# A change to a kernel

A Trainium2 kernel in Tile. Each change is traced through the code before it is run; then its result is given, and at the end why.

## The inputs

From the reference program:

~~~python
D_MODEL = 1024
BATCH = 1
SEQ = 256
DEPTH = 2
GRID_W = 64
CTX_LEN = 256
EPS = 1e-6
MIX_WIDTH = 1024
GMLP_CHUNK = 128
GMLP_GROUPS = 4
GMLP_GROUP_DIM = 128
GMLP_WIDTH = GMLP_GROUPS * GMLP_GROUP_DIM
HGRN_HEADS = 4
HGRN_EXPAND = 128
HGRN_HEAD_V = 128
HGRN_WIDTH = HGRN_HEADS * HGRN_HEAD_V
EVEN_IN = 2 * GMLP_WIDTH + 5 * HGRN_WIDTH
GDN_HEADS = 4
GDN_HEAD_DIM = 128
GDN_WIDTH = GDN_HEADS * GDN_HEAD_DIM
GDN_CONV = 5
MLA_HEADS = 8
MLA_NOPE = 64
MLA_ROPE = 32
MLA_V = 64
MLA_Q_RANK = 256
MLA_KV_RANK = 128
MLA_WIDTH = MLA_HEADS * MLA_V
MLA_SCALE = (MLA_NOPE + MLA_ROPE) ** -0.5
ODD_IN = 4 * GDN_WIDTH + 4 * GDN_HEADS + MLA_Q_RANK + MLA_KV_RANK + MLA_ROPE
ROPE_THETA = 10000.0
ATTN_BLOCK = 128
SCAN_CHUNK = 64
N_GROUPS = 4
EXPERTS_PER_GROUP = 8
N_EXPERTS = N_GROUPS * EXPERTS_PER_GROUP
TOP_K = 2
EXPERT_FF = 512
MOE_BLOCK = 256
kernel_name = 'hybrid_gmlp_hgrn2_gdn_mla_hmoe_trunk'
~~~

The reference program's inputs, by name, type and shape:

~~~text
x: float32 [1, 256, 1024]
c: float32 [1, 1024]
ctx: float32 [1, 256, 1024]
c_ctx: float32 [1024]
ada_w: float32 [2, 1024, 6144]
ada_b: float32 [2, 6144]
norm_mix_w: float32 [2, 1024]
norm_ffn_w: float32 [2, 1024]
even_w_in: float32 [1, 1024, 3584]
even_w_out: float32 [1, 1024, 1024]
gmlp_norm_w: float32 [1, 512]
gmlp_ws: float32 [1, 4, 128, 128]
gmlp_bs: float32 [1, 4, 128]
hgrn_lb_logits: float32 [2, 3, 512]
hgrn_norm_w: float32 [1, 512]
odd_w_in: float32 [1, 1024, 2480]
odd_w_out: float32 [1, 1024, 1024]
gdn_conv_w: float32 [1, 5, 1536]
gdn_a_log: float32 [1, 2, 4]
gdn_dt_bias: float32 [1, 2, 4]
gdn_norm_w: float32 [1, 128]
mla_q_norm_w: float32 [1, 256]
mla_wq_up: float32 [1, 256, 768]
mla_kv_norm_w: float32 [1, 128]
mla_wkv_up: float32 [1, 128, 1024]
mla_qk_norm_q: float32 [1, 96]
mla_qk_norm_k: float32 [1, 96]
router_group_w: float32 [2, 1024, 4]
router_group_b: float32 [2, 4]
router_expert_w: float32 [2, 1024, 32]
router_expert_b: float32 [2, 32]
moe_w_gate: float32 [2, 32, 1024, 512]
moe_w_up: float32 [2, 32, 1024, 512]
moe_w_down: float32 [2, 32, 512, 1024]
~~~

## The kernel

This version passes the check below. Parts that the changes do not touch are left out, as marked.

~~~python
from contextlib import ExitStack
import numpy as np
import concourse.bass as bass
import concourse.tile as tile
from concourse import mybir
from concourse.bass import ds
import concourse._compat as _compat
def _warn_once_fixed(msg, *args, **kwargs):
    kwargs.pop("level", None)
    pass
_compat.warn_once_per_call_stack = _warn_once_fixed
_compat.log.warn_once_per_call_stack = _warn_once_fixed
# ... lines 13 to 15 left out
except Exception:
    pass
# ... lines 18 to 21 left out
I32 = mybir.dt.int32
U8 = mybir.dt.uint8
AF = mybir.ActivationFunctionType
OP = mybir.AluOpType
AX = mybir.AxisListType
PSUM = bass.MemoryType.PSUM
D = 1024
NE = 32
FF = 512
CAP = 64
GRP = 4
# ... lines 33 to 38 stand in the diff
    return ap.bitcast(F32)
def interleave(gens, others):
    gens, others = list(gens), list(others)
    while gens:
        gens = [g for g in gens if next(g, 0) is None]
        others = [g for g in others if next(g, 0) is None]
class Trunk:
    def __init__(self, tc, ins, out, nw=12):
        self.tc = tc
        self.nc = tc.nc
        self.ins = ins
# ... lines 50 to 56 left out
    def consts(self, pool):
# ... lines 58 to 61 left out
        self.ident = pool.tile([128, 128], F32, name="c_ident")
        nc.vector.tensor_scalar(self.ident, it, 0.0, None, op0=OP.is_equal)
# ... lines 64 to 68 left out
        self.slotrow = pool.tile([128, GRP, CAP], F32, name="c_srow")
        nc.gpsimd.iota(self.slotrow, pattern=[[0, GRP], [1, CAP]], base=1, channel_multiplier=0,
                       allow_small_or_imprecise_dtypes=True)
        self.slotp = pool.tile([128, 1], F32, name="c_slotp")
# ... lines 73 to 87 left out
    def wload(self, src, shape):
        w = self.wpool.tile([128, 2048], F32, name="w")
        v = w
        if len(shape) == 3:
            v = w[:, 0:shape[1] * shape[2]].rearrange("p (a b) -> p a b", a=shape[1])
        self.nc.sync.dma_start(v, src)
        return v
    def split(self, src):
        nc = self.nc
        hi = self.whpool.tile([128, 1024], F32R, name="wh", bufs=2)
        n = src.shape[1] * src.shape[2]
        lo = self.whpool.tile([128, 1024], F32R, name="wl", bufs=2)
        hv, lv = [x[:, 0:n].rearrange("p (a b) -> p a b", a=src.shape[1]) for x in (hi, lo)]
        nc.scalar.activation(hv, src, AF.Copy)
        self.lo_eng[0].tensor_tensor(lv, src, f32(hv), op=OP.subtract)
        self.lo_eng = self.lo_eng[1:] + self.lo_eng[:1]
        return hv, lv
    def mm3(self, ps, a, b, start, stop):
        mm = self.nc.tensor.matmul
        mm(ps, a[0], b[0], start=start, stop=False)
        mm(ps, a[0], b[1], start=False, stop=False)
        mm(ps, a[1], b[0], start=False, stop=stop)
    def eload(self, src, shape):
        n = len(self.epools)
        p, name = self.epools[self.ecount % n]
        self.ecount += 1
# ... lines 114 to 139 stand in the diff
        nc = self.nc
        g4, e32 = lg[:, t, 0:4], lg[:, t, 4:36].rearrange("p (g e) -> p g e", g=4)
        mg = pool.tile([128, 1], F32, name="r_mg", bufs=2)
        nc.vector.tensor_reduce(mg, g4, axis=AX.X, op=OP.max)
        a = e32[:, :, :, None].to_broadcast([128, 4, 8, 8])
        b = e32[:, :, None, :].to_broadcast([128, 4, 8, 8])
        gt = pool.tile([128, 4, 8, 8], F32, name="r_gt", bufs=2)
        eq = pool.tile([128, 4, 8, 8], F32, name="r_eq", bufs=2)
        nc.vector.tensor_tensor(eq, b, a, op=OP.is_equal)
        sg = pool.tile([128, 4], F32, name="r_sg", bufs=2)
        nc.vector.scalar_tensor_tensor(sg, g4, mg, self.desc[:, 4:8], op0=OP.is_equal, op1=OP.mult)
        nc.vector.tensor_tensor(gt, b, a, op=OP.is_gt)
        rg = pool.tile([128, 1], F32, name="r_rg", bufs=2)
        nc.vector.tensor_reduce(rg, sg, axis=AX.X, op=OP.max)
        nc.vector.tensor_tensor(eq, eq, self.tie[:, None].to_broadcast([128, 4, 8, 8]), op=OP.mult)
        nc.vector.tensor_scalar(ohg[:, t], sg, rg, None, op0=OP.is_equal)
        nc.vector.tensor_add(gt, gt, eq)
        nc.vector.tensor_reduce(rank[:, t], gt, axis=AX.X, op=OP.add)
        nc.vector.scalar_tensor_tensor(selb[:, t].rearrange("p (g e) -> p g e", g=4), rank[:, t], 1.5,
                                       ohg[:, t, :, None].to_broadcast([128, 4, 8]), op0=OP.is_lt, op1=OP.mult)
        for i, tt in enumerate(before):
            nc.tensor.matmul(pr[:, 32 * t:32 * t + 32], self.ones_bf, selb[:, tt], start=(i == 0), stop=False)
        nc.tensor.matmul(pr[:, 32 * t:32 * t + 32], self.tri_bf, selb[:, t], start=not before, stop=True)
    def route_end(self, NT, lg, ohg, rank, selb, pr, keep, pool, psum):
        nc = self.nc
        pos, whl, counts, posT = keep
# ... lines 166 to 168 left out
        nc.vector.scalar_tensor_tensor(pos, pr[:, 0:NT * 32].rearrange("p (t e) -> p t e", t=NT), 1.0, selb, op0=OP.add,
                                       op1=OP.mult)
        nc.vector.tensor_copy(counts, cnt)
        ptp = psum.tile([128, 512], F32, name="mx", bufs=2)
# ... lines 173 to 175 left out
    def route_weights(self, NT, lg, ohg, rank, whl, pool):
# ... lines 177 to 179 left out
        tmp = pool.tile([128, 512], F32, name="tm", bufs=2)
        parts = [tmp[:, 32 * NT * k:32 * NT * (k + 1)].rearrange("p (t g e) -> p t g e", t=NT, g=4) for k in range(4)]
        oh, m = [], []
        for k in range(2):
            o = parts[k]
            for t in range(NT):
                nc.vector.scalar_tensor_tensor(o[:, t], rank[:, t], float(k), ohg[:, t, :, None].to_broadcast([128, 4, 8]),
                                               op0=OP.is_equal, op1=OP.mult)
            v = parts[2 + k]
            nc.vector.tensor_tensor(v, o, e32, op=OP.mult)
            x = pool.tile([128, NT], F32, name=f"r_m{k}")
            nc.vector.tensor_reduce(x, v.rearrange("p t g e -> p t (g e)"), axis=AX.X, op=OP.add)
            oh.append(o)
            m.append(x)
# ... lines 194 to 197 left out
        nc.vector.tensor_tensor(eg, g4, mg[:, :, None].to_broadcast([128, NT, 4]), op=OP.subtract)
# ... lines 199 to 203 left out
        nc.vector.tensor_reduce(pg, eg, axis=AX.X, op=OP.add)
        nc.vector.scalar_tensor_tensor(pg, d, 1.0, pg, op0=OP.add, op1=OP.mult)
        nc.vector.reciprocal(pg, pg)
        w2 = pool.tile([128, NT], F32, name="r_w2")
        nc.vector.tensor_mul(w2, pg, d)
        wt, wt2 = parts[2:]
        nc.vector.tensor_tensor(wt, oh[0], pg[:, :, None, None].to_broadcast(sh), op=OP.mult)
        nc.vector.tensor_tensor(wt2, oh[1], w2[:, :, None, None].to_broadcast(sh), op=OP.mult)
        nc.vector.tensor_add(wt, wt, wt2)
# ... lines 213 to 347 stand in the diff
        nc.vector.tensor_reduce(v, f32(S).rearrange("p (s t) -> p s t", s=2), axis=AX.X, op=OP.add)
        m = self.mp.tile([128, 8, GRP * CAP], F32, name="xT", bufs=2)
        m = m.rearrange("p c n -> p (c n)")[:, :D]
        nc.scalar.activation(m, mx5[0], AF.Copy, scale=v[:, 0:1])
# ... lines 352 to 399 stand in the diff
        self.overflow(l, NT, h2h, h2l, pos, whl, ov, first, x_sb, mx5)
    def overflow_list(self, NT, counts, pool):
        nc = self.nc
        KB = NT * 128 // CAP
        thr = pool.tile([128, KB], F32, name="ov_thr")
        nc.gpsimd.iota(thr, pattern=[[CAP, KB]], base=CAP, channel_multiplier=0, allow_small_or_imprecise_dtypes=True)
        cmp = pool.tile([128, 512], F32, name="tm", bufs=2)[:, :32 * KB].rearrange("p (e k) -> p e k", k=KB)
        nc.vector.tensor_tensor(cmp, counts[:, :, None].to_broadcast([128, 32, KB]),
                                thr[:, None, :].to_broadcast([128, 32, KB]), op=OP.is_gt)
        ext = pool.tile([128, 32], F32, name="ov_ext")
        nc.vector.tensor_reduce(ext, cmp, axis=AX.X, op=OP.add)
        tot = pool.tile([128, 1], F32, name="ov_tot")
        nc.vector.tensor_reduce(tot, ext, axis=AX.X, op=OP.add)
        nxi = pool.tile([128, 1], I32, name="ov_nxi")
        nc.vector.tensor_copy(nxi, tot)
        return ext, nxi
    def running_sum(self, ext, pool):
        nc = self.nc
        cum = ext
        for s in (1, 2, 4, 8, 16):
            c2 = pool.tile([128, 32], F32, name="ov_cum2", bufs=2)
            nc.vector.tensor_copy(c2[:, 0:s], cum[:, 0:s])
            nc.vector.tensor_add(c2[:, s:], cum[:, s:], cum[:, :32 - s])
            cum = c2
        return cum
    def overflow_block(self, i, NT, ext, cum, pos, whl, pool, out):
        nc = self.nc
        oh = pool.tile([128, 32], F32, name="ov_oh", bufs=2)
        be = pool.tile([128, 2], F32, name="ov_be", bufs=2)
        jk = pool.tile([128, NT, 32], F32, name="ov_jk", bufs=2)
        ei, px, wx = out
        nc.vector.tensor_scalar(oh, cum, float(i), None, op0=OP.is_le)
        nc.vector.tensor_reduce(be[:, 0:1], oh, axis=AX.X, op=OP.add)
        nc.vector.tensor_mul(oh, oh, ext)
        nc.vector.tensor_reduce(be[:, 1:2], oh, axis=AX.X, op=OP.add)
        nc.vector.tensor_scalar(be[:, 1:2], be[:, 1:2], -float(CAP), float(CAP * (i + 1)), op0=OP.mult, op1=OP.add)
        nc.vector.tensor_scalar(ei, be[:, 0:1], 31.0, None, op0=OP.min)
        nc.vector.tensor_scalar(oh, self.erow, be[:, 0:1], None, op0=OP.is_equal)
        ohb = oh[:, None, :].to_broadcast([128, NT, 32])
        nc.vector.tensor_tensor(jk, pos, ohb, op=OP.mult)
        nc.vector.tensor_reduce(px, jk, axis=AX.X, op=OP.add)
        nc.vector.tensor_scalar(px, px, be[:, 1:2], None, op0=OP.subtract)
# ... lines 442 to 464 stand in the diff
        MAXB = 2 * NT * 128 // CAP
        n_blk = nc.values_load(nxi[0:1, 0:1], min_val=0, max_val=MAXB)
        with tc.If(n_blk > first):
            cum = self.running_sum(ext, mp)
            ei = mp.tile([128, MAXB], I32, name="ov_ei")
            px = mp.tile([128, NT, MAXB], F32, name="ov_px")
            wx = mp.tile([128, NT, 2, MAXB], F32, name="ov_wx")
            for i in range(first, MAXB):
                self.overflow_block(i, NT, ext, cum, pos, whl, mp, (ei[:, i:i + 1], px[:, :, i], wx[:, :, :, i]))
            with tc.For_i(first, n_blk, 1) as i:
                e = nc.sync.value_load(ei[0:1, ds(i, 1)], min_val=0, max_val=31)
                W, = self.load_experts(l, [e])
                pc = mp.tile([128, NT], F32, name="ov_pc")
# ... lines 478 to 484 stand in the diff
        nc.gpsimd.tensor_tensor(out, out, self.mhalf[:, 0:1].to_broadcast(list(out.shape)), op=OP.pow)
    def early(self, pool, psum):
        nc = self.nc
        w8 = self.w8
        pw = psum.tile([128, 32], F32, name="ada", bufs=1)
        nc.tensor.transpose(pw, w8, self.ident[0:32, 0:32])
        self.mixw = pool.tile([128, 2, 8], F32, name="k_mixw")
        nc.vector.tensor_copy(self.mixw.rearrange("p l c -> p (l c)"), pw[:, 0:16])
        self.mixb = pool.tile([128, 2, 8], F32, name="k_mixb")
        nc.vector.tensor_copy(self.mixb[:, 0], pw[:, 16:24])
        nc.vector.tensor_scalar_add(self.mixb[:, 1], pw[:, 24:32], 1.0)
        self.m0 = pool.tile([128, 2, 2, 8], F32, name="k_m0")
        self.tri = []
        for n, op in (("U", OP.is_ge), ("L", OP.is_le), ("Us", OP.is_gt), ("Ls", OP.is_lt)):
            t = pool.tile([128, 128], F32R, name="o_" + n)
            nc.vector.tensor_scalar(t, self.iota, 0.0, None, op0=op)
            self.tri.append(t)
# ... lines 502 to 510 left out
        nc.vector.tensor_scalar(self.bm[:, 1], self.bm[:, 1], bp, None, op0=OP.is_equal)
    def ada_dma(self, l, n, c):
        r = slice(2048 * n, 2048 * n + 2048)
# ... lines 514 to 523 left out
        ps = psum.tile([128, 128], F32, name="ada", bufs=1)
# ... lines 525 to 532 left out
        pt = psum.tile([128, 2, 2, 32], F32, name="ada", bufs=1)
# ... lines 534 to 545 left out
        ps = self.ada_ps
# ... lines 547 to 556 left out
    def cond_consts(self, pool):
        nc = self.nc
        cc = pool.tile([128, 2, 8], F32, name="k_cc")
# ... lines 560 to 571 left out
    def colvecs(self, ada, m_shift, m_scale, norm_w, pool, name, ns):
        nc = self.nc
        B = pool.tile([128, ns, 8], F32, name=name + "B")
        A = pool.tile([128, ns, 8], F32, name=name + "A")
# ... lines 576 to 586 left out
    def ffn_mods(self, l, NS, ada, dram, pool, psum):
        nc = self.nc
        A, B = self.ffc[l] = self.colvecs(ada, 3, 4, self.ins["norm_ffn_w"][l], pool, f"f{l}", NS)
# ... lines 590 to 594 left out
        R = 16 * NS
        ps = psum.tile([128, 512], F32, name="ada", bufs=1)
# ... lines 597 to 610 left out
    def norm_T(self, xt, hT, pool, ptile, mods, ahead, inplace=False):
        nc = self.nc
        NS = len(xt) // 2
# ... lines 614 to 629 left out
        def chunk(c2):
            A, B = mods(c2)
# ... lines 632 to 649 left out
    def mix_mods(self, l, r, pool, psum):
        nc = self.nc
        pt = psum.tile([128, 4, 4, 32], F32, name="ada", bufs=1)
        for c in range(4):
            nc.tensor.transpose(pt[:, c].rearrange("p j s -> p (j s)"), r[:, c * 128:(c + 1) * 128], self.ident)
        pt = pt.rearrange("p c j s -> p j c s")
        w = self.mixw[:, l]
        A = pool.tile([128, 2, 8], F32, name=f"mA{l}")
        B = pool.tile([128, 2, 8], F32, name=f"mB{l}")
# ... lines 659 to 666 left out
        self.M, self.Ml, self.C, self.Cl = [], [], [], []
# ... lines 668 to 707 left out
    def win_dma(self, wv, c0, n=512):
        return [self.wload(wv[:, 4 * h:4 * h + 4, c0:c0 + n], [128, 4, n]) for h in range(2)]
    def proj_blocks(self, hT, W, tiles, acc, n=512, fill=None, before=None):
        ps = {}
# ... lines 712 to 725 left out
    def proj_T(self, hT, W, acc, T, fill=None):
        ps = {}
# ... lines 728 to 750 left out
        ps = psum.tile([128, 512], F32, name="mx", bufs=2)
# ... lines 752 to 758 left out
    def cat_transpose(self, src, dst, psum, bufs=2, name="mx"):
        nc = self.nc
        pt = psum.tile([128, 4, 128], F32, name=name, bufs=bufs)
# ... lines 762 to 766 left out
        pt = psum.tile([128, 4, 128], F32, name=name, bufs=bufs)
# ... lines 768 to 775 left out
    def hgrn(self, qT, kk, lfh, lfl, V, sgw, recT, ylast, pool, epool, psum):
# ... lines 777 to 815 left out
                ps = psum.tile([128, 4, 128], F32, name="mx", bufs=2)
# ... lines 817 to 864 left out
        def outp(t, y=None):
            O = psum.tile([128, 4, 128], F32, name="o", bufs=1)
# ... lines 867 to 873 left out
            last = y is not None
# ... lines 875 to 896 left out
        def head(t, first=False):
# ... lines 898 to 916 left out
    def even_mixer(self, ada, cat, S, fill, mods):
        nc, tc, ins = self.nc, self.tc, self.ins
        NT = 4
        mixT = self.mixT
        with tc.tile_pool(reuse_waits="tile", name="ev", bufs=1) as keep:
# ... lines 922 to 927 left out
            with tc.tile_pool(reuse_waits="tile", name="evh", bufs=1) as hTp, \
                    tc.tile_pool(reuse_waits="tile", name="evps", bufs=1, space=PSUM) as psum, ExitStack() as pst:
# ... lines 930 to 934 left out
                with self.xst:
                    xp, xt = self.xin
                    chunk = self.norm_T(xt, hT, xp, lambda i: psum.tile([128, 2, 256], F32, name="mx", bufs=2), mods, 2, True)
                    pz = self.proj_blocks(hT, S["z0"], range(NT), acc, before=chunk)
                    ws = xp.tile([128, 4, 128], F32, name="ws_in")
                    nc.sync.dma_start(ws, ins["gmlp_ws"][0].rearrange("g p q -> p g q"))
                    pw = psum.tile([128, 4, 128], F32, name="mx", bufs=2)
# ... lines 942 to 946 left out
                    pb = psum.tile([128, 4, 128], F32, name="mx", bufs=2)
# ... lines 948 to 987 left out
            with tc.tile_pool(reuse_waits="tile", name="hg", bufs=1) as pool, tc.tile_pool(reuse_waits="tile", name="hgps", bufs=1, space=PSUM) as psum:
                with tc.tile_pool(reuse_waits="tile", name="hgc", bufs=1) as hc:
# ... lines 990 to 994 left out
    def even_stream(self, key, hh):
# ... lines 996 to 1000 left out
        c0 = {"z0": 0, "z1": 512, "f0": 2048, "f1": 2560, "q": 1024, "i": 1536, "g": 3072}[key]
# ... lines 1002 to 1005 left out
    def out_proj(self, NT, catT, W, mx2, x_sb, pool, psum, done, late):
        nc = self.nc
        for s in reversed(range(NT // 2)):
# ... lines 1009 to 1029 left out
            for i in range(2):
                t = 2 * s + i
                for h in range(2):
                    tm = pool.tile([128, 512], F32, name="otm", bufs=2)
                    nc.vector.tensor_mul(tm, ps[i, h], mx2[s][:, 512 * h:512 * h + 512])
                    xv = x_sb[:, t, 512 * h:512 * h + 512]
                    (nc.gpsimd if h else nc.vector).tensor_add(xv, xv, tm)
            done((2 * s, 2 * s + 1))
    def router_mods(self, l, NS, AB, pool, psum):
        nc = self.nc
        A, B = AB
# ... lines 1041 to 1055 left out
    def ffn_logits(self, t, x, rwA, cst, lg, pool, psum):
        nc = self.nc
        xT = pool.tile([128, 8, 128], F32, name="xTt", bufs=2)
        xc = x.rearrange("p (k c) -> p c k", c=8)
        for c4 in range(2):
            ps = psum.tile([128, 4, 128], F32, name="mx", bufs=2)
# ... lines 1062 to 1117 left out
    def odd_mixer(self, ada, x_sb, x_done, S):
        nc, tc, ins = self.nc, self.tc, self.ins
        NT = 4
        held = ExitStack()
        keep = held.enter_context(tc.tile_pool(reuse_waits="tile", name="od", bufs=1, side="right"))
# ... lines 1123 to 1140 left out
        hp = xst.enter_context(tc.tile_pool(reuse_waits="tile", name="odh", bufs=1, side="right"))
        psum = xst.enter_context(tc.tile_pool(reuse_waits="tile", name="odps", bufs=1, space=PSUM))
        hT = [hp.tile([128, 8, 512], F32R, name=f"hT{i}") for i in range(2)]
        with tc.tile_pool(reuse_waits="tile", name="odx", bufs=1) as xp:
# ... lines 1145 to 1154 left out
        pc = psum.tile([128, 12, 8], F32, name="mx", bufs=2)
# ... lines 1156 to 1197 left out
                pt = psum.tile([128, 4, 128], F32, name="mx", bufs=2)
# ... lines 1199 to 1209 left out
        def conv(kind, w0, pa):
            ns = 1 if kind == "q" else 2
            T = 256 * ns
# ... lines 1213 to 1247 left out
                    kk = psum.tile([128, 4, 128], F32, name="mx", bufs=2)
# ... lines 1249 to 1258 left out
                pt = psum.tile([128, 4, 128], F32, name="mx", bufs=2)
# ... lines 1260 to 1264 left out
                pt = psum.tile([128, 4, 128], F32, name="mx", bufs=2)
# ... lines 1266 to 1294 left out
        with tc.tile_pool(reuse_waits="tile", name="gd2", bufs=1, side="right") as p2, tc.tile_pool(reuse_waits="tile", name="mla", bufs=1) as mp, \
                tc.tile_pool(reuse_waits="tile", name="gdps", bufs=1, space=PSUM) as psum:
# ... lines 1297 to 1303 left out
            def inverses(ts):
                for c in range(4):
                    B = Ball[:, :, ts[0]:ts[0] + 2].rearrange("p d t h i -> p d (t h) i")[:, :, :, 32 * c:32 * c + 32]
                    nc.scalar.activation(B, B, AF.Copy, scale=bv[:, c:c + 1])
                return [self.gdn_inverse(d, t, Ball, XD, Xf, p2, psum) for t in ts for d in range(2)]
            with tc.tile_pool(reuse_waits="tile", name="mla1", bufs=1) as p1:
# ... lines 1310 to 1318 left out
            with tc.tile_pool(reuse_waits="tile", name="mla2", bufs=1) as p1:
# ... lines 1320 to 1331 left out
    def decay(self, lhs, msk, lacol, pool, psum, g, ps, rl):
        nc = self.nc
        r = []
        for i, x in enumerate(lacol):
            r.append(pool.tile([128, 512], x.dtype, name=rl[i], bufs=ps[1]))
# ... lines 1337 to 1339 left out
        ps = psum.tile([128, 512], F32, name=ps[0], bufs=2)
# ... lines 1341 to 1346 left out
    def gdn_decays(self, la, Ball, tri, keep, pool, psum):
        nc = self.nc
        U, L, Us, Ls = tri
# ... lines 1350 to 1365 left out
    def gdn_solve(self, Ball, XD, pool):
        nc = self.nc
        sy = pool.tile([128, 32, 32], F32, name="sys")
        xs = pool.tile([128, 32, 32], F32, name="xsy")
# ... lines 1370 to 1391 left out
    def gdn_inverse(self, d, t, Ball, XD, Xf, pool, psum):
        nc, bm = self.nc, self.bm
        O = Ball[:, d, t]
        eng = nc.gpsimd if d else nc.vector
        X = pool.tile([128, 4, 128], F32, name="iX", bufs=4)
# ... lines 1397 to 1399 left out
        pt = psum.tile([128, 4, 128], F32, name="mx", bufs=3)
# ... lines 1401 to 1405 left out
        pt = psum.tile([128, 4, 128], F32, name="mx", bufs=3)
# ... lines 1407 to 1411 left out
        src = X
        for it in range(3):
# ... lines 1414 to 1416 left out
            src = O if it == 2 else cur
# ... lines 1418 to 1421 left out
            pt = psum.tile([128, 4, 128], F32, name="mx", bufs=3)
# ... lines 1423 to 1426 left out
    def gdn_scan(self, k_tok, v_tok, kT, qT, rq, zs, beta, la, ee, Xf, tri, pool, psum):
        nc = self.nc
        U, L, Us, Ls = tri
# ... lines 1430 to 1432 left out
        def scan(d):
            S = None
            for step in range(4):
# ... lines 1436 to 1438 left out
                if S is None:
                    R = v_tok[:, t]
                else:
                    ps = psum.tile([128, 4, 128], F32, name="mx", bufs=3)
                    for h in range(4):
                        nc.tensor.matmul(ps[:, h], kT[:, h, tl], S[:, h], start=True, stop=True)
                    R = pool.tile([128, 4, 128], F32, name="R", bufs=2)
# ... lines 1446 to 1448 left out
                    Rb = pool.tile([128, 4, 128], F32, name="R", bufs=2) if S is None else R
# ... lines 1450 to 1471 left out
                    ps = psum.tile([128, 4, 128], F32, name="mx", bufs=3)
# ... lines 1473 to 1491 left out
                    ps = psum.tile([128, 4, 128], F32, name="mx", bufs=3)
# ... lines 1493 to 1545 left out
        nc, ins = self.nc, self.ins
# ... lines 1547 to 1556 left out
        pt = psum.tile([128, 4, 128], F32, name="at", bufs=2)
        wc = pool.tile([96, 3], F32, name="wc")
# ... lines 1559 to 1569 left out
                    ps = psum.tile([128, 512], F32, name="at", bufs=2)
# ... lines 1571 to 1578 left out
                ps = psum.tile([128, 4, 128], F32, name="at", bufs=2)
# ... lines 1580 to 1588 left out
                pt = psum.tile([128, 4, 128], F32, name="at", bufs=2)
# ... lines 1590 to 1605 left out
            ps = psum.tile([128, 512], F32, name="at", bufs=2)
# ... lines 1607 to 1637 left out
            y = pool.tile([128, 8, 64], F32, name="mo", bufs=1)
# ... lines 1639 to 1643 left out
    pos = np.arange(256)
# ... lines 1645 to 1654 left out
    M = np.zeros((128, 2, 8, 128), np.float32)
# ... lines 1656 to 1669 left out
def build(tc, ins, out):
    nc = tc.nc
    K = Trunk(tc, ins, out)
    top = ExitStack()
    cp = top.enter_context(tc.tile_pool(reuse_waits="tile", name="c", bufs=1))
    K.wpool = top.enter_context(tc.tile_pool(reuse_waits="tile", name="w", bufs=NW))
# ... lines 1676 to 1683 left out
    S = {}
# ... lines 1685 to 1689 left out
    held = ExitStack()
    K.mixT = held.enter_context(tc.tile_pool(reuse_waits="tile", name="cat", bufs=1, side="right")).tile(
# ... lines 1692 to 1696 left out
    xt, first = [], []
    for t in range(4):
        xt.append(xp.tile([128, D], F32, name="x", bufs=4))
        nc.sync.dma_start(xt[-1], ins["x" if t < 2 else "ctx"][0][(t % 2) * 128:(t % 2) * 128 + 128])
    K.xin = xp, xt
    first = [K.first_dma(0)]
# ... lines 1703 to 1707 left out
        S[key] = []
# ... lines 1709 to 1734 left out
    for l in range(2):
        NT = 4 - 2 * l
        NS = NT // 2
        xst = ExitStack()
        xp = xst.enter_context(tc.tile_pool(reuse_waits="tile", name="xs", bufs=1))
        x_sb = xp.tile([128, NT, D], F32, name="x_sb")
# ... lines 1741 to 1746 left out
        mx5 = [xp.tile([128, D], F32, name=f"mx5_{s}") for s in range(NS)]
        hst = ExitStack()
        hp = hst.enter_context(tc.tile_pool(reuse_waits="tile", name="h2", bufs=1))
        h2h = hp.tile([128, NT, 8, 128], F32R, name="h2h")
        h2l = hp.tile([128, NT, 8, 128], F32R, name="h2l")
        pos = hp.tile([128, NT, 32], F32, name="r_pos")
        whl = hp.tile([128, NT, 64], F32R, name="r_whl")
        counts = hp.tile([128, 32], F32, name="r_cnt")
# ... lines 1755 to 1757 left out
        posT = hp.tile([32, NT * 128], F32R, name="r_posT")
        with tc.tile_pool(reuse_waits="tile", name="po", bufs=1) as pp, tc.tile_pool(reuse_waits="tile", name="pops", bufs=1, space=PSUM) as pps:
# ... lines 1760 to 1786 left out
            wx = wst.enter_context(tc.tile_pool(reuse_waits="tile", name="wx", bufs=NX[l], side="right"))
# ... lines 1788 to 1799 left out
        with tc.tile_pool(reuse_waits="tile", name="mo", bufs=1) as K.mp, \
                tc.tile_pool(reuse_waits="tile", name="mops", bufs=1, space=PSUM) as K.mps:
# ... lines 1802 to 1831 left out
    ins = {n: nc.dram_tensor(n + "_in", a.shape, mybir.dt.from_np(a.dtype), kind="ExternalInput").ap()
           for n, a in arrays.items()}
# ... lines 1834 to 1838 left out
~~~

## The check

Each version is built for the chip and then run in the instruction-level simulator with its race detector on. The run must end, and the outputs must be finite and agree with the reference within bounds. A version can fail by a data race, a semaphore race, a deadlock, NaN or inf, wrong values, a read of memory that it has not written, or a refusal by the build. The simulator fills memory that was never written with NaN and refuses most reads of bytes that still belong to an earlier tile. Tile gives a tile its slot at its first write; tiles of one tag take their slots in the order in which the code first writes them, while other ready work may be reordered; a deadlock over slots is found when the kernel is built. The race detector takes semaphore waits and drains, with what follows from them, as order. Queue order serves between TensorE's matmuls and transposes, except in the row-tile case below; on another engine it does not order a compute instruction's write after an earlier compute instruction's read, whatever the distance. It also counts as data races, when nothing orders them, two engines on one PSUM bank and 32-partition quadrant, reads included; two matmuls from different row tiles of one tiling mode into one bank and quadrant; and two Pool instructions in which different Q7 cores both read or both write the same 16 partitions, the cores being counted from each operand's start partition. A wait on an engine's compute instruction covers its earlier compute instructions. Most reads of SBUF or PSUM bytes last written under another tensor's name are refused, padding included.

## Change 1, to the kernel above

~~~diff
--- before.py
+++ after.py
@@ -33,6 +33,7 @@
 NW = 5
 NX = (5, 9)
 NZ = (0, 0)
+EXTRA = 3
 ADA_STEPS = 2
 ADA_C = (8, 0, 1, 2, 3, 4, 5, 6, 7)
 def f32(ap):
@@ -114,26 +115,26 @@
         w = p.tile([128, 2048], F32, name=name)
         self.nc.sync.dma_start(w.rearrange("p (a b) -> p a b", a=shape[1]), src)
         return w.rearrange("p (a b) -> p a b", a=shape[1])
-    def expert_loads(self, l, es):
+    def gate_up_loads(self, l, e, out):
+        g = self.ins["moe_w_gate"][l, e].rearrange("(p c) f -> p c f", c=8)
+        u = self.ins["moe_w_up"][l, e].rearrange("(p c) f -> p c f", c=8)
+        for h in range(2):
+            out[0].append(self.eload(g[:, 4 * h:4 * h + 4], [128, 4, 512]))
+            yield
+            out[1].append(self.eload(u[:, 4 * h:4 * h + 4], [128, 4, 512]))
+            yield
+    def down_loads(self, l, es, outs):
+        for h in range(2):
+            for e, out in zip(es, outs):
+                d = self.ins["moe_w_down"][l, e].rearrange("(c p) f -> p c f", p=128)
+                out[2].append(self.eload(d[:, 2 * h:2 * h + 2], [128, 2, 1024]))
+                yield
+    def load_experts(self, l, es):
         out = [([], [], []) for e in es]
-        def loads():
-            for e, (G, U, W) in zip(es, out):
-                g = self.ins["moe_w_gate"][l, e].rearrange("(p c) f -> p c f", c=8)
-                u = self.ins["moe_w_up"][l, e].rearrange("(p c) f -> p c f", c=8)
-                for h in range(2):
-                    G.append(self.eload(g[:, 4 * h:4 * h + 4], [128, 4, 512]))
-                    yield
-                    U.append(self.eload(u[:, 4 * h:4 * h + 4], [128, 4, 512]))
-                    yield
-            for e, (G, U, W) in zip(es, out):
-                d = self.ins["moe_w_down"][l, e].rearrange("(c p) f -> p c f", p=128)
-                for h in range(2):
-                    W.append(self.eload(d[:, 2 * h:2 * h + 2], [128, 2, 1024]))
-                    yield
-        return out, loads()
-    def load_experts(self, l, es):
-        out, loads = self.expert_loads(l, es)
-        for _ in loads:
+        for e, o in zip(es, out):
+            for _ in self.gate_up_loads(l, e, o):
+                pass
+        for _ in self.down_loads(l, es, out):
             pass
         return out
     def route_tile(self, t, before, lg, ohg, rank, selb, pr, pool):
@@ -213,135 +214,128 @@
         wt = wt.rearrange("p t g e -> p t (g e)")
         nc.vector.tensor_copy(whl[:, :, 0:32], wt)
         nc.vector.tensor_tensor(whl[:, :, 32:64], wt, f32(whl[:, :, 0:32]), op=OP.subtract)
-    def gather(self, NT, h2h, h2l, whl, gt, ne, weights=None):
+    def gather(self, NT, h2h, h2l, gt, ne):
         nc = self.nc
         N = ne * CAP
-        R = whl.shape[2]
-        xT = self.mp.tile([128, 8, GRP * CAP], F32, name="xT", bufs=2)[:, :, :N]
-        for c2 in range(4):
-            ps = self.mps.tile([128, 512], F32, name="xg", bufs=1).rearrange("p (k n) -> p k n", k=2)
-            for k in range(2):
-                c = 2 * c2 + k
+        if ne == 1:
+            xT = self.mp.tile([128, 8, CAP], F32, name="xT1")
+        else:
+            xT = self.mp.tile([128, 8, GRP * CAP], F32, name="xT", bufs=2)
+        per = 512 // N
+        def part(c0):
+            ps = self.mps.tile([128, 512], F32, name="xg", bufs=1).rearrange("p (k n) -> p k n", k=per)
+            for k in range(per):
                 i = 0
                 for t in range(NT):
                     for src in (h2h, h2l):
-                        nc.tensor.matmul(ps[:, k, :N], src[:, t, c, :], gt[t], start=(i == 0),
-                                         stop=(i == 2 * NT - 1))
+                        nc.tensor.matmul(ps[:, k], src[:, t, c0 + k, :], gt[t], start=(i == 0), stop=(i == 2 * NT - 1))
                         i += 1
             if self.slot_mods is None:
-                nc.scalar.activation(xT[:, 2 * c2:2 * c2 + 2, :], ps[:, :, :N], AF.Copy)
+                nc.scalar.activation(xT[:, c0:c0 + per, :], ps, AF.Copy)
             else:
                 A, B = self.slot_mods
-                for k in range(2):
-                    c = 2 * c2 + k
-                    nc.vector.tensor_scalar(xT[:, c], ps[:, k, :N], A[:, 0, c:c + 1], B[:, 0, c:c + 1], op0=OP.mult, op1=OP.add)
-        if weights:
-            weights()
-        pw = self.mps.tile([128, 512], F32, name="mx", bufs=1)
-        for t in range(NT):
-            nc.tensor.matmul(pw[0:R, :N], whl[:, t, :], gt[t], start=(t == 0), stop=(t == NT - 1))
-        wrow = self.mp.tile([64, GRP * CAP], F32, name="wrow", bufs=2)[0:R, :N]
-        nc.scalar.activation(wrow, pw[0:R, :N], AF.Copy)
-        return xT, wrow
-    def slot_weights(self, wrow, slots, M, cols):
-        nc = self.nc
-        R = wrow.shape[0]
-        ptw = self.mps.tile([128, 512], F32, name="mx", bufs=1)
-        nc.tensor.transpose(ptw[:M, 0:R], wrow[:, slots:slots + M], self.ident[0:R, 0:R])
-        ws = self.mp.tile([128, 1], F32, name="ws", bufs=2)
-        wl = self.mp.tile([128, 64], F32, name="wl", bufs=2)
-        nc.vector.tensor_copy(wl[:M, 0:R], ptw[:M, 0:R])
-        for j, (a, b) in enumerate(cols):
-            r = slice(64 * j, 64 * j + 64)
-            nc.vector.tensor_add(ws[r], wl[r, a:a + 1], wl[r, b:b + 1])
-        return ws
-    def experts(self, pair_w, xT, slots, ws, posbc, NT, x_sb, mx5, last=False):
-        nc = self.nc
-        ne = len(pair_w)
-        M = ne * CAP
+                for k in range(per):
+                    c = c0 + k
+                    nc.vector.tensor_scalar(xT[:, c], ps[:, k], A[:, 0, c:c + 1], B[:, 0, c:c + 1], op0=OP.mult, op1=OP.add)
+        return xT, [lambda c0=c0: part(c0) for c0 in range(0, 8, per)]
+    def slot_weights(self, NT, gt, whl, M, cols):
+        nc = self.nc
+        R = whl.shape[2]
+        n = len(cols)
+        pw = self.mps.tile([128, 512], F32, name="mx", bufs=1).rearrange("p (n r) -> p n r", r=64)
+        for i in range(n):
+            for t in range(NT):
+                nc.tensor.matmul(pw[:M, i, 0:R], gt[t][:, i * M:(i + 1) * M], whl[:, t, :], start=(t == 0), stop=(t == NT - 1))
+        wl = self.mp.tile([128, 2, 64], F32, name="wl", bufs=2)
+        nc.vector.tensor_copy(wl[:M, 0:n, 0:R], pw[:M, 0:n, 0:R])
+        ws = self.mp.tile([128, 2], F32, name="ws", bufs=3)
+        for i in range(n):
+            for j, (a, b) in enumerate(cols[i]):
+                r = slice(64 * j, 64 * j + 64)
+                nc.vector.tensor_add(ws[r, i:i + 1], wl[r, i, a:a + 1], wl[r, i, b:b + 1])
+        return [ws[:, i:i + 1] for i in range(n)]
+    def unit(self, W, xT, slots, ws, posbc, NT, x_sb, mx5, last=False):
+        nc = self.nc
         T = NT * 128
-        S = self.mp.tile([128, 512], F32R, name="S", bufs=2)
-        nc.vector.tensor_scalar(S[:M, :T], posbc, self.slotp[:M], None, op0=OP.is_equal)
-        a = self.mp.tile([128, 512], F32, name="a", bufs=2)
-        def hidden(j):
-            G, U, _ = pair_w[j]
+        u = {}
+        def hidden(j, hooks=()):
+            if "a" not in u:
+                u["a"] = self.mp.tile([128, 512], F32, name="a", bufs=2)
+            a, (G, U, _) = u["a"], W()[j]
             gu = self.mps.tile([128, 512], F32, name="gu", bufs=2)
-            g, u = gu[64 * j:64 * j + 64], gu[64 - 64 * j:128 - 64 * j]
-            xs = xT[:, :, slots + j * CAP:slots + (j + 1) * CAP]
+            g, v = gu[64 * j:64 * j + 64], gu[64 - 64 * j:128 - 64 * j]
+            xs = xT()[:, :, slots + j * CAP:slots + (j + 1) * CAP]
+            hooks = dict(hooks)
             for c in range(8):
                 nc.tensor.matmul(g, xs[:, c, :], G[c // 4][:, c % 4, :], start=(c == 0), stop=(c == 7))
-                nc.tensor.matmul(u, xs[:, c, :], U[c // 4][:, c % 4, :], start=(c == 0), stop=(c == 7))
-            sg = self.mp.tile([128, 512], F32, name="sg", bufs=1)
-            nc.scalar.activation(sg[64 * j:64 * j + 64], g, AF.Silu)
-            nc.vector.tensor_mul(a[64 * j:64 * j + 64], sg[64 * j:64 * j + 64], u)
-        def hidden_T(r):
-            n = r.stop - r.start
+                nc.tensor.matmul(v, xs[:, c, :], U[c // 4][:, c % 4, :], start=(c == 0), stop=(c == 7))
+                if c == 7:
+                    sg = self.mp.tile([128, 512], F32, name="sg", bufs=1)
+                    nc.scalar.activation(sg[64 * j:64 * j + 64], g, AF.Silu)
+                    nc.vector.tensor_mul(a[64 * j:64 * j + 64], sg[64 * j:64 * j + 64], v)
+                for f in hooks.get(c, ()):
+                    f()
+        def places():
+            M = len(W()) * CAP
+            p = posbc()
+            S = u["S"] = self.mp.tile([128, 512], F32R, name="S", bufs=2)
+            nc.vector.tensor_scalar(S[:M, :T], p, self.slotp[:M], None, op0=OP.is_equal)
+        def turn():
+            M = len(W()) * CAP
             pt = self.mps.tile([128, 512], F32, name="mx", bufs=1)
             for c in range(4):
-                nc.tensor.transpose(pt[:, c * n:(c + 1) * n], a[r, c * 128:(c + 1) * 128], self.ident[r, r])
-            aT = self.mp.tile([128, 4, M], F32, name="aT", bufs=2)[:, :, :n]
-            nc.vector.tensor_copy(aT, pt[:, :4 * n].rearrange("p (c m) -> p c m", c=4))
-            return aT
-        def down(j, aT, y, h, c):
-            nc.tensor.matmul(y[64 * j:64 * j + 64], aT[:, c], pair_w[j][2][c // 2][:, c % 2, 512 * h:512 * h + 512],
-                             start=(c == 0), stop=(c == 3))
-        ys, py, mz = [], [], mx5
-        if last:
-            if len(mx5) == 2:
-                mz = self.slot_mx5(S, mx5)
-            hidden(0)
-            aT = hidden_T(slice(0, 64))
-            hidden(1)
-            py = [self.mps.tile([128, 512], F32, name="y", bufs=2) for h in range(2)]
-            for j in range(2):
+                nc.tensor.transpose(pt[:, c * M:(c + 1) * M], u["a"][:M, c * 128:(c + 1) * 128], self.ident[:M, :M])
+            aT = u["aT"] = self.mp.tile([128, 4, M], F32, name="aT", bufs=2)
+            nc.vector.tensor_copy(aT, pt[:, :4 * M].rearrange("p (c m) -> p c m", c=4))
+        def down():
+            ne = len(W())
+            M = ne * CAP
+            mz = mx5
+            if last and len(mx5) == 2:
+                mz = self.slot_mx5(u["S"], mx5)
+            y = [self.mps.tile([128, 512], F32, name="y", bufs=2) for h in range(2)]
+            for cc in range(2):
                 for h in range(2):
-                    for c in range(4):
-                        down(j, aT, py[h], h, c)
-                if not j:
-                    aT = hidden_T(slice(64, 128))
-        else:
-            for j in range(ne):
-                hidden(j)
-            aT = hidden_T(slice(0, M))
-        for h in range(2):
-            if last:
-                y = py[h]
-            else:
-                y = self.mps.tile([128, 512], F32, name="y", bufs=2)
-                for c in range(4):
-                    for j in range(ne):
-                        down(j, aT[:, :, 64 * j:64 * j + 64], y, h, c)
-            yh = self.mp.tile([128, 512], F32R, name=f"yh{h}", bufs=1)
-            yl = self.mp.tile([128, 512], F32R, name=f"yl{h}", bufs=1)
-            if len(mz) == 1:
-                yv = self.mp.tile([128, 512], F32, name="tm", bufs=2)
-                nc.vector.scalar_tensor_tensor(yv[:M], y[:M], ws[:M], mz[0][:M, 512 * h:512 * h + 512], op0=OP.mult,
-                                               op1=OP.mult)
-                nc.scalar.activation(yh[:M], yv[:M], AF.Copy)
-                (nc.vector if last else nc.gpsimd).tensor_tensor(yl[:M], yv[:M], f32(yh[:M]), op=OP.subtract)
-            else:
-                nc.scalar.activation(yh[:M], y[:M], AF.Copy, scale=ws[:M])
-                nc.vector.scalar_tensor_tensor(yl[:M], y[:M], ws[:M], f32(yh[:M]), op0=OP.mult, op1=OP.subtract)
-            ys.append((yh, yl))
-        i = 0
-        for t in range(NT):
-            s = S[:M, t * 128:(t + 1) * 128]
-            for h, (yh, yl) in enumerate(ys):
-                p = self.mps.tile([128, 512], F32, name="gu" if last and i % 4 > 1 else "sc", bufs=2)
-                nc.tensor.matmul(p, s, yh[:M], start=True, stop=False)
-                nc.tensor.matmul(p, s, yl[:M], start=False, stop=True)
-                xv = x_sb[:, t, 512 * h:512 * h + 512]
-                if len(mz) == 2:
-                    tm = self.mp.tile([128, 512], F32, name="tm", bufs=2)
-                    nc.vector.tensor_mul(tm, p, mx5[t // 2][:, 512 * h:512 * h + 512])
-                    (nc.gpsimd if h else nc.vector).tensor_add(xv, xv, tm)
-                elif last and i % 4 == 2:
-                    tm = self.mp.tile([128, 512], F32, name="a", bufs=2)
-                    nc.scalar.activation(tm, p, AF.Copy)
-                    nc.gpsimd.tensor_add(xv, xv, tm)
+                    for c in (2 * cc, 2 * cc + 1):
+                        for j in range(ne):
+                            r = slice(64 * j, 64 * j + 64)
+                            nc.tensor.matmul(y[h][r], u["aT"][:, c, r], W()[j][2][cc][:, c % 2, 512 * h:512 * h + 512],
+                                             start=(c == 0), stop=(c == 3))
+            w = ws()[:M]
+            ys = []
+            for h in range(2):
+                yh = self.mp.tile([128, 512], F32R, name=f"yh{h}", bufs=1)
+                yl = self.mp.tile([128, 512], F32R, name=f"yl{h}", bufs=1)
+                if len(mz) == 1:
+                    yv = self.mp.tile([128, 512], F32, name="tm", bufs=2)
+                    nc.vector.scalar_tensor_tensor(yv[:M], y[h][:M], w, mz[0][:M, 512 * h:512 * h + 512], op0=OP.mult,
+                                                   op1=OP.mult)
+                    nc.scalar.activation(yh[:M], yv[:M], AF.Copy)
+                    (nc.vector if last else nc.gpsimd).tensor_tensor(yl[:M], yv[:M], f32(yh[:M]), op=OP.subtract)
                 else:
-                    nc.vector.tensor_add(xv, xv, p)
-                i += 1
+                    nc.scalar.activation(yh[:M], y[h][:M], AF.Copy, scale=w)
+                    nc.vector.scalar_tensor_tensor(yl[:M], y[h][:M], w, f32(yh[:M]), op0=OP.mult, op1=OP.subtract)
+                ys.append((yh, yl))
+            def scatter(t):
+                for h, (yh, yl) in enumerate(ys):
+                    i = 2 * t + h
+                    s = u["S"][:M, t * 128:(t + 1) * 128]
+                    p = self.mps.tile([128, 512], F32, name="gu" if last and i % 4 > 1 else "sc", bufs=2)
+                    nc.tensor.matmul(p, s, yh[:M], start=True, stop=False)
+                    nc.tensor.matmul(p, s, yl[:M], start=False, stop=True)
+                    xv = x_sb[:, t, 512 * h:512 * h + 512]
+                    if len(mz) == 2:
+                        tm = self.mp.tile([128, 512], F32, name="tm", bufs=2)
+                        nc.vector.tensor_mul(tm, p, mx5[t // 2][:, 512 * h:512 * h + 512])
+                        (nc.gpsimd if h else nc.vector).tensor_add(xv, xv, tm)
+                    elif last and i % 4 == 2:
+                        tm = self.mp.tile([128, 512], F32, name="a", bufs=2)
+                        nc.scalar.activation(tm, p, AF.Copy)
+                        nc.gpsimd.tensor_add(xv, xv, tm)
+                    else:
+                        nc.vector.tensor_add(xv, xv, p)
+            return [lambda t=t: scatter(t) for t in range(NT)]
+        return hidden, places, turn, down
     def slot_mx5(self, S, mx5):
         nc = self.nc
         v = self.mp.tile([128, 2], F32, name="sv")
@@ -352,48 +346,103 @@
         nc.vector.scalar_tensor_tensor(m, mx5[1], v[:, 1:2], m, op0=OP.mult, op1=OP.add)
         return [m]
     def moe_weights(self, l):
-        self.W, self.seq = {}, []
-        for e in range(0, NE, 2):
-            (self.W[e], self.W[e + 1]), loads = self.expert_loads(l, [e, e + 1])
-            self.seq.append(loads)
-        self.ahead = (x for loads in self.seq for x in loads)
+        first = 1 - l
+        self.W = [[([], [], []) for _ in range(2)] for _ in range(NE // 2)]
+        es = [(2 * p, 2 * p + 1) for p in range(NE // 2)]
+        if first:
+            self.W.insert(EXTRA, [([], [], [])])
+            es.insert(EXTRA, None)
+        def loads():
+            for k in range(len(es)):
+                if es[k] is None:
+                    es[k] = (self.extra(),)
+                yield from self.gate_up_loads(l, es[k][0], self.W[k][0])
+                if k:
+                    yield from self.down_loads(l, es[k - 1], self.W[k - 1])
+                if len(es[k]) == 2:
+                    yield from self.gate_up_loads(l, es[k][1], self.W[k][1])
+            yield from self.down_loads(l, es[-1], self.W[-1])
+        self.ahead = loads()
         for _ in range(len(self.epools)):
             next(self.ahead)
     def moe(self, l, NT, h2h, h2l, pos, whl, counts, weights, first, posT, x_sb, mx5, early):
         nc, tc = self.nc, self.tc
         T = NT * 128
-        W, seq = self.W, self.seq
-        for g in range(NE // GRP):
+        xTs, wss = {}, {}
+        def group(g):
             gt = []
             for t in range(NT):
                 x = self.mp.tile([128, GRP, CAP], F32R, name="gt", bufs=4)
                 nc.vector.tensor_tensor(x, self.slotrow, pos[:, t, g * GRP:(g + 1) * GRP, None]
                                         .to_broadcast([128, GRP, CAP]), op=OP.is_equal)
                 gt.append(x.rearrange("p a b -> p (a b)"))
-            xT, wrow = self.gather(NT, h2h, h2l, whl, gt, GRP, None if g else weights)
-            if g == 0:
-                ov = self.overflow_list(NT, counts, self.mp)
-                if first:
-                    ei = self.mp.tile([128, 1], I32, name="ov_e0")
-                    px = self.mp.tile([128, NT], F32, name="ov_p0")
-                    wx = self.mp.tile([128, NT, 2], F32, name="ov_w0")
-                    self.overflow_block(0, NT, ov[0], self.running_sum(ov[0], self.mp), pos, whl, self.mp, (ei, px, wx))
-                for p, loads in enumerate(seq):
-                    for _ in loads:
-                        pass
-                    if first and p == 2:
-                        e = nc.sync.value_load(ei[0:1, 0:1], min_val=0, max_val=31)
-                        WX, = self.load_experts(l, [e])
-            for p in range(GRP // 2):
-                e = g * GRP + 2 * p
-                pb = self.mps.tile([128, 512], F32, name="mx", bufs=1)
-                sr = self.mp.tile([32, 2, CAP], F32R, name="sr", bufs=2)
-                nc.gpsimd.tensor_copy(sr, self.ident[0:32, e:e + 2, None].to_broadcast([32, 2, CAP]))
-                nc.tensor.matmul(pb[:, :T], sr.rearrange("p a b -> p (a b)"), posT, start=True, stop=True)
-                ws = self.slot_weights(wrow, 2 * p * CAP, 2 * CAP, [(e, 32 + e), (e + 1, 33 + e)])
-                self.experts([W[e], W[e + 1]], xT, 2 * p * CAP, ws, pb[:, :T], NT, x_sb, mx5, e == NE - 2)
-                if first and e == 4:
-                    self.extra_block(WX, px, wx, NT, h2h, h2l, x_sb, mx5)
+            xTs[g], parts = self.gather(NT, h2h, h2l, gt, GRP)
+            def w():
+                e = [GRP * g + 2 * p for p in range(GRP // 2)]
+                wss[g] = self.slot_weights(NT, gt, whl, 2 * CAP, [[(i, 32 + i), (i + 1, 33 + i)] for i in e])
+            return parts + [w]
+        def places(e):
+            pb = self.mps.tile([128, 512], F32, name="mx", bufs=1)
+            sr = self.mp.tile([32, 2, CAP], F32R, name="sr", bufs=2)
+            nc.gpsimd.tensor_copy(sr, self.ident[0:32, e:e + 2, None].to_broadcast([32, 2, CAP]))
+            nc.tensor.matmul(pb[:, :T], sr.rearrange("p a b -> p (a b)"), posT, start=True, stop=True)
+            return pb[:, :T]
+        with tc.manual_schedule(engines={mybir.EngineType.PE}):
+            *parts, w0 = group(0)
+            for f in parts:
+                f()
+            weights()
+            ov = self.overflow_list(NT, counts, self.mp)
+            extra = None
+            if first:
+                ei = self.mp.tile([128, 1], I32, name="ov_e0")
+                px = self.mp.tile([128, NT], F32, name="ov_p0")
+                wx = self.mp.tile([128, NT, 2], F32, name="ov_w0")
+                self.overflow_block(0, NT, ov[0], self.running_sum(ov[0], self.mp), pos, whl, self.mp, (ei, px, wx))
+                self.extra = lambda: nc.sync.value_load(ei[0:1, 0:1], min_val=0, max_val=31)
+            for _ in self.ahead:
+                pass
+            units = []
+            for p in range(NE // 2):
+                g, i = p // 2, p % 2
+                units.append((p, self.unit(lambda k=len(units): self.W[k], lambda g=g: xTs[g], 2 * i * CAP,
+                                           lambda g=g, i=i: wss[g][i], lambda p=p: places(2 * p), NT, x_sb, mx5,
+                                           p == NE // 2 - 1)))
+                if first and len(units) == EXTRA:
+                    extra = self.extra_block(lambda: self.W[EXTRA], px, wx, NT, h2h, h2l, whl, x_sb, mx5)
+                    units.append((None, extra[1]))
+            scat, gath = [], []
+            def some(q, n=1):
+                for _ in range(min(n, len(q))):
+                    q.pop(0)()
+            before = None
+            for k, (p, (hidden, place, turn, down)) in enumerate(units):
+                if p is not None and p % 2 == 0 and p // 2 + 1 < NE // GRP:
+                    gath += group(p // 2 + 1)
+                if before:
+                    hidden(0, {3: [lambda: some(scat), before[1]], 7: [lambda: some(scat)]})
+                    before[2]()
+                    if extra and k == EXTRA - 1:
+                        some(extra[0], 9)
+                    if p is not None:
+                        some(gath)
+                    some(scat, 9)
+                    scat += before[3]()
+                else:
+                    hidden(0)
+                    w0()
+                    some(gath)
+                if p is None:
+                    some(scat)
+                else:
+                    some(gath, 1 if p % 2 == 0 else 9)
+                    lastp = [place] if k == len(units) - 1 else []
+                    hidden(1, {3: [lambda: some(scat)] + lastp, 7: [lambda: some(scat)]})
+                before = hidden, place, turn, down
+            some(scat, 9)
+            turn()
+            for f in down():
+                f()
         early()
         self.epools = self.epools[NW:]
         self.ecount = 0
@@ -442,23 +491,28 @@
         for k in range(2):
             nc.vector.tensor_tensor(jk, f32(whl[:, :, 32 * k:32 * k + 32]), ohb, op=OP.mult)
             nc.vector.tensor_reduce(wx[:, :, k], jk, axis=AX.X, op=OP.add)
-    def extra_block(self, W, px, wx, NT, h2h, h2l, x_sb, mx5):
+    def extra_block(self, W, px, wx, NT, h2h, h2l, whl, x_sb, mx5):
         nc, mp = self.nc, self.mp
         T = NT * 128
-        w2 = mp.tile([128, NT, 2], F32R, name="ov_w2")
-        nc.vector.tensor_copy(w2, wx)
-        gt = []
-        pb = self.mps.tile([128, 512], F32, name="mx", bufs=1)
-        for t in range(NT):
-            x = mp.tile([128, GRP, CAP], F32R, name="gt", bufs=4)
-            nc.vector.tensor_scalar(x[:, 0], self.slotrow[:, 0], px[:, t:t + 1], None, op0=OP.is_equal)
-            gt.append(x[:, 0])
-            nc.tensor.transpose(pb[0:64, t * 128:(t + 1) * 128], px[:, t:t + 1].to_broadcast([128, 64]), self.ident)
-        S = mp.tile([128, 512], F32, name="ov_S")
-        nc.scalar.activation(S[0:64, :T], pb[0:64, :T], AF.Copy)
-        xT, wrow = self.gather(NT, h2h, h2l, w2, gt, 1)
-        ws = self.slot_weights(wrow, 0, CAP, [(0, 1)])
-        self.experts([W], xT, 0, ws, S[0:64, :T], NT, x_sb, mx5)
+        have = {}
+        def prepare():
+            w2 = mp.tile([128, NT, 2], F32R, name="ov_w2")
+            nc.vector.tensor_copy(w2, wx)
+            gt = []
+            for t in range(NT):
+                x = mp.tile([128, GRP, CAP], F32R, name="gt", bufs=4)
+                nc.vector.tensor_scalar(x[:, 0], self.slotrow[:, 0], px[:, t:t + 1], None, op0=OP.is_equal)
+                gt.append(x[:, 0])
+            have["xT"], parts = self.gather(NT, h2h, h2l, gt, 1)
+            for f in parts:
+                f()
+            have["ws"], = self.slot_weights(NT, gt, w2, CAP, [[(0, 1)]])
+        def places():
+            pb = self.mps.tile([128, 512], F32, name="mx", bufs=1)
+            for t in range(NT):
+                nc.tensor.transpose(pb[0:64, t * 128:(t + 1) * 128], px[:, t:t + 1].to_broadcast([128, 64]), self.ident)
+            return pb[0:64, :T]
+        return [prepare], self.unit(W, lambda: have["xT"], 0, lambda: have["ws"], places, NT, x_sb, mx5)
     def overflow(self, l, NT, h2h, h2l, pos, whl, ov, first, x_sb, mx5):
         nc, tc, mp = self.nc, self.tc, self.mp
         ext, nxi = ov
@@ -478,7 +532,13 @@
                 nc.vector.tensor_copy(pc, px[:, :, ds(i, 1)].rearrange("p t o -> p (t o)"))
                 wc = mp.tile([128, NT, 2], F32, name="ov_wc")
                 nc.vector.tensor_copy(wc, wx[:, :, :, ds(i, 1)].rearrange("p t k o -> p t (k o)"))
-                self.extra_block(W, pc, wc, NT, h2h, h2l, x_sb, mx5)
+                parts, (hidden, places, turn, down) = self.extra_block(lambda: [W], pc, wc, NT, h2h, h2l, whl, x_sb, mx5)
+                parts[0]()
+                hidden(0)
+                places()
+                turn()
+                for f in down():
+                    f()
     def rsqrt(self, out, ss, n):
         nc = self.nc
         nc.vector.tensor_scalar(out, ss, 1.0 / n, 1e-6, op0=OP.mult, op1=OP.add)
~~~

### Trace

1. The diff, in order.
- `EXTRA = 3` is the index of the extra unit.
- Loads: `gate_up_loads`, `down_loads` and `load_experts` replace `expert_loads`. Expert weight slots are touched.
- `gather` returns a list of delayed parts. It touches `xg` (PSUM, one buffer), `xT` (two buffers) and a new `xT1`.
- `slot_weights` computes weights directly from `gt` and `whl`. It touches `mx`, `wl` and `ws`; `wrow` goes away.
- `experts` becomes `unit` with `hidden, places, turn, down`. It touches `a`, `sg`, `gu`, `S`, `mx`, `aT`, `y`, `yh/yl`, `sc`, `tm`.
- `moe_weights` builds one load generator with the extra expert inserted at index 3.
- `moe` gets `group`, the queues `gath` and `scat`, and `tc.manual_schedule(engines={mybir.EngineType.PE})`.
- `extra_block` gets a delayed `prepare`, with four `gt` tiles; `ov_S` is gone. `overflow` calls the pieces in sequence.

2. Load order against use order. For layer 0, `self.W.insert(EXTRA, ...)` makes index 3 the single expert. Loads run: k=0, 4 + 4; k=1, gate/up 4, `down_loads` of unit 0 4, gate/up 4; k=2 the same, 32 loads in all; k=3, 4 for the extra expert, then 4 down tiles of unit 2. TensorE use in the main loop is `hidden(0` of k, `before[3]()` of k-1, `hidden(1` of k. That is the load order. Inside `down`, `for cc in range(2)` reads `[2][cc]` for both experts, matching `for h in range(2): for e, out in zip(es, outs)`. The weight slots recycle in order.

3. Does the generator ask for the extra expert before `self.extra` exists? The first 32 loads do not touch it, and `self.extra = lambda: nc.sync.value_load(...)` is set before `for _ in self.ahead`. The epool list is left out, so its length is not counted; the two NX/NW constants suggest well under 32. Nothing failing follows from the printed lines.

4. Unit indices. `lambda k=len(units): self.W[k]` binds at creation: p=0,1,2 give k=0,1,2. Then `len(units) == EXTRA` appends the extra unit at 3, and p=3 gets k=4. W and units agree. The extra unit has `len(W())` 1, so M=64, and `u["a"][:M]` was written by `hidden(0)`.

5. `slot_weights` operands. `gt[t][:, i*M:(i+1)*M]` is [128, 128] stationary, `whl[:, t, :]` is [128, 64] moving, and the output is `pw[:M, i, 0:R]`. Both are F32R and each group closes before the next begins, so a `start` that clears the bank's bits destroys no open sum; the Trainium skill says on its PSUM page that only bits are cleared, not data. Two groups of 64 floats fit one bank. The extra block has R=2 and M=64; the copy reads only `[:M, 0:n, 0:R]`, which was written.

6. `xT` with two buffers. `group(g+1)` is made at unit p=2g, and its first write comes after that unit's `hidden(0)`. The tile of g-1 was last read by `hidden(1)` of unit 2g-1, earlier on TensorE. The extra unit has `xT1`. This closes.

7. `gt` has `bufs=4`, and layer 0 has `NT = 4 - 2 * l` = 4, so one group fills every slot. At k=0, `gath += group(1)` writes four more tiles while `w0` still has to read group 0's. Does that lock? TensorE's order is `hidden(0)`, `w0()`, then group 1's first part. Neither `hidden(0)` nor `w0` reads group 1's tiles. They can finish, free the slots and let VectorE write group 1. VectorE is not in the manual set, so the stalled `gt` writes need not block the SiLU multiply. No cycle here.

8. Queue by hand. Each group yields 512/256 = 2 chunks per part, so four parts plus `w`: five entries. k=0: `some(gath)` leaves 4, and `some(gath, 1 if p % 2 == 0 else 9)` leaves 3. k=1: `some(gath)` leaves 2, then `some(gath, 9)` leaves 0. All readers of group 1's `gt` have therefore been issued by the end of k=1, and its slots can be freed.

9. k=2, p=2. `p % 2 == 0 and p // 2 + 1 < NE // GRP` is 2 < 8, so `gath += group(2)` runs. `group` writes its tiles at once:
`x = self.mp.tile([128, GRP, CAP], F32R, name="gt", bufs=4)` and `nc.vector.tensor_tensor(x, ...)`. These are `gt` tiles 9 to 12 and they take all four slots. Their only readers are the five delayed closures now in `gath`.

10. Next in k=2: `hidden(0, ...)` with the `places` of unit 1, then `before[2]()`, then
`if extra and k == EXTRA - 1: some(extra[0], 9)`. With k=2 this is true, and `some(gath)` has not run yet. `prepare` writes four more tiles of the same pool and tag: `x = mp.tile([128, GRP, CAP], F32R, name="gt", bufs=4)`. These are tiles 13 to 16. `for f in parts: f()` then issues matmuls reading `gt[t]`, and `slot_weights` issues more.

11. Can tiles 13 to 16 obtain slots? Tile 13 needs tile 9 released. Tile 9 is read by group 2's parts and `w`, called at `some(gath)` after `prepare`. TensorE is under `manual_schedule`, so group 2's matmuls stand behind those of `prepare`. Those of `prepare` need tile 13 written. The circle is: tile 13 write, release of tile 9, group 2's matmuls, `prepare`'s matmuls, tile 13 write.

12. Could another order escape it? Exchanging first writes of `gt` is excluded, since one tag's tiles are first written in code order and group 2's come first. Letting group 2's matmuls overtake is excluded by the manual order. It is also excluded by `name="xg", bufs=1`: `prepare` writes its `xg` tile in code before group 2's first part does. That tile must be written and released first. The circle therefore does not rest on the manual scheduling alone.

13. Does this path run? `moe_weights` sets `first = 1 - l`, so layer 0 has the extra entry `None`, which only works when `moe` also has `first` true and sets `self.extra`. The branch `if first and len(units) == EXTRA` makes `extra` non-empty. The unrolled Python loop then reaches k=2 with no data dependence.

14. Remaining places, briefly. PSUM tags in this pool: `xg` 1, `mx` 1, `gu` 2, `y` 2, `sc` 2, eight banks in all. `xT1` adds 2 KiB per partition while `ov_S` gives up 2 KiB and `wrow` 2 KiB, so no space question arises. The last unit gets `place` through `lastp`, so `S` exists before the final `down()`. In `overflow` the pieces run in order with one set of four `gt` tiles, so there is no overlap.

15. Ranking. One fault is found, and it holds on every schedule: in layer 0 at k=2 the extra block asks for four `gt` slots while group 2 holds all four, and group 2's readers are queued behind the extra block on TensorE. The scheduler assigns slots at build time, so the expected result is a deadlock reported by the build.

Verdict before the run: it deadlocks (chance of passing: 4 in 100).

### Result

The version deadlocked.

~~~text
DeadlockException: Deadlock detected!
Tile gt_4390 (needed by I-4391, InstTensorScalarPtr from kernel.py::504) is waiting for a slot of tag 'gt' (without tag= or offset=, a tile's tag is its name) of pool 'mo' (bufs=4); all of that tag's slots are held by gt_4321, gt_4323, gt_4325, gt_4327.
Tile sr_5057 (needed by I-5058, InstTensorCopy from kernel.py::387) is waiting for a slot of tag 'sr' (without tag= or offset=, a tile's tag is its name) of pool 'mo' (bufs=2); all of that tag's slots are held by sr_4603, sr_4893.
Tile w_3735 (needed by I-3736, InstDMACopy from kernel.py::116) is waiting for a slot of tag 'w' (without tag= or offset=, a tile's tag is its name) of pool 'w' (bufs=5); all of that tag's slots are held by w_3706, w_3718, w_3720, w_3731, w_3733.
If the tiles on a line above must be live at the same time, raise bufs= for their tag or give some of them another tag.
  line 1895, in kernel: with tile.TileContext(nc, schedule_with_timeline_sim=True) as tc:
~~~

## Trying a fix

Step 11 found this: gt_4390 is the first tile of `prepare`, and gt_4321, gt_4323, gt_4325, gt_4327 are group 2's. The sr_5057 and w_3735 lines probably follow from stalled TensorE. The extra block needs its own tag, since its four tiles overlap a live group's.

~~~diff
--- before.py
+++ after.py
@@ -501,7 +501,7 @@
             gt = []
             for t in range(NT):
-                x = mp.tile([128, GRP, CAP], F32R, name="gt", bufs=4)
-                nc.vector.tensor_scalar(x[:, 0], self.slotrow[:, 0], px[:, t:t + 1], None, op0=OP.is_equal)
-                gt.append(x[:, 0])
+                x = mp.tile([128, CAP], F32R, name="gx", bufs=4)
+                nc.vector.tensor_scalar(x[:, :], self.slotrow[:, 0], px[:, t:t + 1], None, op0=OP.is_equal)
+                gt.append(x[:, :])
             have["xT"], parts = self.gather(NT, h2h, h2l, gt, 1)
             for f in parts:
~~~

The four `gx` tiles no longer wait for group 2, so the matmuls of `prepare` can run and release `xg` before group 2's parts. They take 4 x 256 bytes, less than the 4 KiB freed with `wrow` and `ov_S`, even beside `xT1` and the wider `wl`. By the queues, `ws`, `S` and `xT` also close. The risk is a later fault that the deadlock hid, in left-out code or the new TensorE order. Chance of passing: 77 in 100.

The patched version passed the check.

The pass confirms that the overlap of two blocks under one tag was the fault, and that no second one in the printed queues stops the check; the patched version was not run on a chip. The patch cures the fault and adds no order. It gives up no part of the change, only 1 KiB per partition for `gx`. Moving `gath += group(p // 2 + 1)` below `some(extra[0], 9)` would be another place to mend, not tried.

## Why change 1 failed

The rule is stated under "The check": a slot is given at the first write, and tiles of one tag are first written in code order. A tile whose readers are issued later in code therefore holds its slot meanwhile, and a block of the same tag in between, whose own readers must run before those readers, needs slots beyond the held ones. Here all four were held, and the readers that would free them stood behind the matmuls of `prepare`. The old `extra_block` used `gt` too, but `gather` issued all readers of a group before the next `gt` write.

On a chip. The build stops while the instructions are being ordered, so no program exists and nothing reaches a chip.

The trace in hindsight. The forecast was right, and steps 9 to 11 decided it. The message confirms the tag, the four holders and the instruction kind. The queue count in step 8 (5, 4, 3, then 2, 0) holds on recounting. Step 3 rests on a guess about the left-out epool list ("suggest well under 32"), and step 13 infers `first` in `moe` from `moe_weights`, because the caller is left out; the result settles that the extra block was reached. The pass of the patched version settles the doubts about load order, `slot_weights` and space, for the simulator only.

To carry over. When a change turns a block's matmuls into delayed closures but still writes their input tiles at once, count that tag's slots at each point where another block of the same tag is written. Where the slots run short, check that the readers of the held tiles can run without waiting for that block's own readers.
